# A change to a kernel

A Trainium2 kernel in Tile. Each change is traced through the code before it is run; then its result is given, and at the end why.

## The inputs

From the reference program:

~~~python
D_MODEL = 1024
BATCH = 1
SEQ = 256
DEPTH = 1
HG_HEADS = 4
HG_HEAD_K = 128
HG_HEAD_V = 128
HG_KEY = HG_HEADS * HG_HEAD_K
HG_VAL = HG_HEADS * HG_HEAD_V
GLA_HEADS = 4
GLA_HEAD_K = 64
GLA_HEAD_V = 128
GLA_KEY = GLA_HEADS * GLA_HEAD_K
GLA_VAL = GLA_HEADS * GLA_HEAD_V
GLA_GATE_RANK = 16
GLA_GATE_NORMALIZER = 16.0
MIX_WIDTH = HG_VAL + GLA_VAL
IN_SPLITS = (HG_KEY, HG_KEY, HG_VAL, HG_VAL, GLA_KEY, GLA_KEY, GLA_VAL, GLA_GATE_RANK, GLA_VAL)
IN_WIDTH = sum(IN_SPLITS)
CHUNK = 64
PEER_HEADS = 8
PEER_N_KEYS = 128
PEER_N_EXPERTS = PEER_N_KEYS * PEER_N_KEYS
PEER_QUERY_DIM = 256
PEER_HALF = PEER_QUERY_DIM // 2
PEER_TOPK = 16
PEER_BLOCK = 128
EPS = 1e-6
N_BRANCH = 4
BRANCH_W = D_MODEL // 2
DN_HEADS = 4
DN_DK = BRANCH_W // DN_HEADS
DN_DV = BRANCH_W // DN_HEADS
DN_CHUNK = 64
CONV_W = 4
GM_GROUPS = 4
GM_CH = BRANCH_W // GM_GROUPS
GM_CHUNK = 128
SW_HEADS = 8
SW_KV_HEADS = 2
SW_HD = BRANCH_W // SW_HEADS
SW_WINDOW = 128
SW_BLOCK = 128
MEM_LEN = 256
def setup_inputs(seed=0):
    out = dict(first_inputs(seed))
    for name, value in second_inputs(seed + 1).items():
        if name != "x":
            out[name + "_2"] = value
    return out
def setup_inputs(seed=0):
    import zlib
    import numpy as np
    out = dict(_drawn_inputs(seed))
    spreads = {}
    factors = {'hg_lower_logits': 4.292,
     'hg_norm_g': 3.03,
     'gla_norm_g': 2.877,
     'norm_mem_2': 6.334,
     'sinks_2': 120.897,
     'dn_norm_2': 4.532,
     'gm_norm_2': 8.0,
     'spatial_b_2': 5.462,
     'norm2_g': 2.878}
    for name, (base, spread) in spreads.items():
        noise = np.random.default_rng([zlib.crc32(name.encode()), seed]).standard_normal(out[name].shape)
        drawn = base * np.exp(spread * noise) if base else spread * noise
        out[name] = __import__('jax').numpy.asarray(drawn.astype(out[name].dtype))
    for name, factor in factors.items():
        out[name] = (out[name] * factor).astype(out[name].dtype)
    return out
~~~

## The kernel

This version passes the check below. Parts that the changes do not touch are left out, as marked.

~~~python
from contextlib import ExitStack
import numpy as np
import concourse.bass as bass
import concourse.tile as tile
from concourse import mybir
from concourse._compat import with_exitstack
F32 = mybir.dt.float32
F32R = mybir.dt.float32r
BF = mybir.dt.bfloat16
I32 = mybir.dt.int32
U32 = mybir.dt.uint32
AF = mybir.ActivationFunctionType
# ... lines 13 to 15 left out
P = 128
T = 256
NB = T // P
# ... lines 19 to 22 left out
AHEAD, LAG = (3, 4), (2, 3)
N_SLOT, N_PAIR = 28, 6
N_EARLY, N_LATE = 8, 4
# ... lines 26 to 29 left out
LEVELS = (1, 2, 4, 8, 16, 32, 64)
# ... lines 31 to 35 left out
(G_IN, G_V, G_G, G_OUT, G_Q, G_OUT2, G_MEM, G_QKV, G_SWQ, G_XMQ, Z_GU, Z_GV, G_AGAIN, Z_GZ, Z_SW, Z_XM, Z_DN, G_GATE,
 G_O2, G_END) = (0, 3, 5, 7, 9, 12, 15, 17, 20, 21, 22, 23, 24, 29, 30, 31, 32, 33, 45, 47)
AGAIN = G_AGAIN - G_QKV
STREAM = (*range(12), 7, 8, *range(12, 22), *range(15, 20), *range(22, 40))
SPLIT = ((G_IN, G_Q), (Z_GU, G_AGAIN), (Z_GZ, G_END))
UP_B, UP_C, UP_M, UP_A = 0, 1, 2, 3
def run(*gens):
    live = list(gens)
    while live:
        for g in list(live):
            try:
                next(g)
            except StopIteration:
                live.remove(g)
def weave(main, fill, rate):
    due, more, i = 0.0, True, 0
    for waits in main:
        if waits is True:
            next(fill)
            yield
            continue
        due += rate(i) if callable(rate) else rate
        i += 1
        while more and due >= 1.0:
            due -= 1.0
            try:
                next(fill)
            except StopIteration:
                more = False
        yield
    yield from fill
def pace(main, step, fills, gap):
    now, wake = 0.0, {f: 0.0 for f in fills}
    def go(f):
        try:
            r = next(f)
            wake[f] = now + (gap if r is None else step if r is True else r)
        except StopIteration:
            del wake[f]
    for waits in main:
        if waits is not True:
            now += step
        elif wake:
            now = max(now, min(wake.values()))
        for f in [f for f in wake if wake[f] <= now]:
            go(f)
    while wake:
        now = max(now, min(wake.values()))
        go(min(wake, key=wake.get))
def until(d, *keys):
    for _ in range(10000):
        if all(k in d for k in keys):
            return
        yield True
    raise KeyError(keys)
def together(*gens):
    live = list(gens)
    while live:
        said = []
        for g in list(live):
            try:
                said.append(next(g))
            except StopIteration:
                live.remove(g)
        if live:
            yield max((r for r in said if r), default=None)
def chain(*gens):
    for g in gens:
        yield from g
@with_exitstack
def kernel_body(ctx, tc, I, out, dbg=None):
    nc = tc.nc
    dbg = dbg or {}
    V, S, G, TE = nc.vector, nc.scalar, nc.gpsimd, nc.tensor
    cpool = ctx.enter_context(tc.tile_pool(name="consts", bufs=1))
    big = ctx.enter_context(tc.tile_pool(name="big", bufs=N_SLOT))
# ... lines 112 to 118 stand in the diff
        return big.tile([P, 1024], dt, tag="slot", name=name)
    def slot3(name, n, w=P, dt=F32):
        return slot(name, dt)[:, :n * w].rearrange("p (a b) -> p a b", b=w)
    def early3(name, n, w=P, dt=F32):
        t = early.tile([P, 1024], dt, tag="early", name=name)
        return t[:, :n * w].rearrange("p (a b) -> p a b", b=w)
    turn = {"at": 0, "ring": N_PAIR}
    def pair(name, dt=F32):
        k = turn["at"] % turn["ring"]
        turn["at"] += 1
# ... lines 129 to 136 stand in the diff
    raw, parts = {}, {}
    state = {"next": 0, "cut": 0, "depth": 8, "ahead": N_PAIR - 2, "share": 2}
    def is_split(i):
        return any(4 * a <= i < 4 * b for a, b in SPLIT)
    def chunks(t):
        return t.rearrange("p (c n) -> p c n", c=2)
# ... lines 143 to 149 stand in the diff
        S.copy(hi, x)
        (eng or V).tensor_tensor(out=lo, in0=x, in1=hi.bitcast(F32), op=OP.subtract)
# ... lines 152 to 158 stand in the diff
                    hi, lo = wp[:, :1024], wp[:, 1024:]
                cut(raw[i], hi, lo, eng or (G if state["pool"] and i % state["share"] == 0 else V))
                parts[i] = chunks(hi), chunks(lo)
        state["cut"] = max(state["cut"], min(n, state["next"]))
    def wt(g, c):
        i = 4 * g + c // 2
        load_to(i + 1 + state["depth"])
        cut_to(i + 1 + state["ahead"])
        return chunks(raw[i])[:, c % 2]
    def wt2(g, c):
        wt(g, c)
        return [p[:, c % 2] for p in parts[4 * g + c // 2]]
    xv = I["x"].rearrange("o (b p) d -> p (o b) d", p=P)
    xr = [slot(f"x{b}") for b in range(NB)]
    mats = cpool.tile([P, 4, P], F32, name="mats")
    ident, tri, low, up = [mats[:, i] for i in range(4)]
    chan = cpool.tile([P, C_END], F32, name="chan")
    lvl = cpool.tile([P, 7, P], F32, name="lvl")
    w_low = slot("w_low")
    w_glow, w_gup = w_low[:, :KC * 16].rearrange("p (c n) -> p c n", c=KC), w_low[:16, 512:768]
    rows = cpool.tile([P, R_END], F32, name="rows")
    nc.sync.dma_start(out=xr[0], in_=xv[:, 0])
    nc.sync.dma_start(out=mats, in_=I["mats"])
    nc.sync.dma_start(out=xr[1], in_=xv[:, 1])
    nc.sync.dma_start(out=chan, in_=I["chan"])
    load_to(4)
    nc.sync.dma_start(out=w_glow, in_=I["w_glow"].rearrange("p (c n) -> p c n", c=KC))
    nc.sync.dma_start(out=w_gup, in_=I["gla_w_gate_up"][0])
    load_to(6)
    nc.sync.dma_start(out=rows, in_=I["rows"][:, :R_END].to_broadcast([P, R_END]))
    load_to(8)
    nc.sync.dma_start(out=lvl, in_=I["lvl"])
    def row(i, name, queue=S):
        t = slot(name)
        queue.dma_start(out=t, in_=I["gains"][i:i + 1].to_broadcast([P, D]))
        return t
    one = cpool.tile([P, 1], F32, name="one")
    V.memset(one, 1.0)
    warm = cpool.tile([P, 1], F32, name="warm")
    S.activation(warm, one, AF.Exp)
    mhalf = cpool.tile([P, 1], F32, name="mhalf")
    V.memset(mhalf, -0.5)
    iota16 = cpool.tile([P, 16], BF, name="iota16")
    G.iota(iota16, pattern=[[1, 16]], base=0, channel_multiplier=0, allow_small_or_imprecise_dtypes=True)
    def bank(name, tag="pj"):
        return psum.tile([P, 512], F32, tag=tag, name=name)
    def bank4(name, tag="ps"):
        return bank(name, tag).rearrange("p (a b) -> p a b", b=P)
    def small(name, *shape, dt=F32, bufs=2):
        return work.tile([P, *shape], dt, tag=name, name=name, bufs=bufs)
    def rstd(ss, n, scale, name, eps=EPS):
        t = small(f"rsa{n}", n)
        V.tensor_scalar(t, ss, scale, eps, op0=OP.mult, op1=OP.add)
        r = small(f"rsb{n}", n)
        if state["pool"]:
            G.tensor_tensor(out=r, in0=t, in1=mhalf.to_broadcast([P, n]), op=OP.pow)
            return r
        ri, u = r.bitcast(I32), small(f"rsc{n}", n)
        V.tensor_single_scalar(ri, t.bitcast(I32), 1, op=OP.logical_shift_right)
        V.tensor_scalar(ri, ri, -1.0, float(0x5F3759DF), op0=OP.mult, op1=OP.add)
        for _ in range(3):
            V.scalar_tensor_tensor(u, r, -0.5, r, op0=OP.mult, op1=OP.mult)
            V.tensor_tensor(out=u, in0=u, in1=t, op=OP.mult)
            V.scalar_tensor_tensor(r, u, 1.5, r, op0=OP.add, op1=OP.mult)
        return r
    state.update(pool=True, pe=0.0)
    def pe(us):
        state["pe"] += us
    def row_rstd(x, width, name, junk=None):
        ss = small("ss", 1)
        j = slot(f"{name}_sq") if junk is None else junk
        S.activation(j[:, :width], x, AF.Square, accum_out=ss)
        return rstd(ss, 1, 1.0 / width, name)
    def rstd2(ss):
        t = small("rst2", 2)
        V.tensor_scalar(t[:, 0:1], ss[:, 0:1], ss[:, 1:2], EPS, op0=OP.add, op1=OP.add)
        G.tensor_tensor(out=t[:, 1:2], in0=t[:, 0:1], in1=mhalf, op=OP.pow)
        return t[:, 1:2]
    def halves_rstd(x, junk, adds, meanwhile=lambda: None):
        ss = small("ssh", 2)
        for nh in range(2):
            s = slice(nh * 512, (nh + 1) * 512)
            adds[nh](s)
            S.activation(junk[:, s], x[:, s], AF.Square, scale=D ** -0.5, accum_out=ss[:, nh:nh + 1])
        r = rstd2(ss)
        meanwhile()
        return r
    def transposed(x, put, n=KC, scale=None):
        for h in range(n // 4):
            pt = bank4("pt")
            for c in range(4):
                cc = 4 * h + c
                if scale is None:
                    TE.transpose(pt[:, c], x[:, cc * P:(cc + 1) * P], ident)
                else:
                    TE.matmul(pt[:, c], x[:, cc * P:(cc + 1) * P], scale, start=True, stop=True)
# ... lines 255 to 267 left out
        V.tensor_tensor(out=o, in0=pt, in1=gain[:, 4 * h:4 * h + 4, None].to_broadcast([P, 4, P]), op=OP.mult)
    def mm3(ps, first, second, start, stop):
        (fh, fl), (sh, sl) = first, second
        TE.matmul(ps, fh, sh, start=start, stop=False)
        TE.matmul(ps, fh, sl, start=False, stop=False)
        TE.matmul(ps, fl, sh, start=False, stop=stop)
    def proj_tok(g, xT, name, n=KC, c0=0, w0=0):
        ps = bank(name)
# ... lines 276 to 294 left out
    def scaled(x, name):
        xs = slot(f"{name}_s")
        r = row_rstd(x, D, name, xs)
        V.tensor_scalar(xs, x, r, None, op0=OP.mult)
# ... lines 299 to 301 left out
    xT = [early3(f"xT{b}", 8) for b in range(NB)]
    def norm1(b):
        tb = slice(b * P, (b + 1) * P)
        def put(h, pt):
# ... lines 306 to 308 left out
            else:
                for c in range(4):
                    S.activation(t[:, c], pt[:, c], AF.Copy, scale=chan[:, C_N1 + 4 * h + c:C_N1 + 4 * h + c + 1])
# ... lines 312 to 326 left out
    def bounds():
        V.tensor_tensor(out=lb[:, 0], in0=l0, in1=l1, op=OP.max)
        V.tensor_tensor(out=lb[:, 1], in0=l0, in1=lb[:, 0], op=OP.subtract)
        V.tensor_tensor(out=lb[:, 2], in0=l1, in1=lb[:, 0], op=OP.subtract)
        S.activation(lb[:, 1:3], lb[:, 1:3], AF.Exp)
        V.tensor_tensor(out=lb[:, 3], in0=lb[:, 1], in1=lb[:, 2], op=OP.add)
        V.reciprocal(lb[:, 4], lb[:, 3])
        V.tensor_tensor(out=fb, in0=lb[:, 2], in1=lb[:, 4], op=OP.mult)
        V.tensor_scalar(fb, fb, 0.5, None, op0=OP.mult)
        V.tensor_tensor(out=fa, in0=lb[:, 1], in1=lb[:, 4], op=OP.mult)
        V.tensor_tensor(out=fa, in0=fa, in1=fb, op=OP.add)
        V.tensor_scalar(nfb, fb, -1.0, None, op0=OP.mult)
        cut(w_glow, gls[0], gls[1])
    q1 = [early3(f"q1{b}", 6) for b in range(NB)]
    k1 = [early3(f"k1{b}", 6) for b in range(NB)]
    f1 = [early3(f"f1{b}", 6) for b in range(NB)]
    v1 = [slot3(f"v1{b}", 8) for b in range(NB)]
    og = [slot3(f"og{b}", 8) for b in range(NB)]
    def chan_pair(g, hh, name):
        ps = bank(name)
# ... lines 347 to 349 left out
    def by_block(ap, b):
        return ap.rearrange("p (j b t) -> p j b t", j=2, b=NB)[:, :, b]
    def front_chan():
        two = psum.tile([P, 2, 512], F32, tag="acc", bufs=1, name="hf")
# ... lines 354 to 357 left out
        for h in range(4):
            th = small("th", 512)[:, :T]
            S.activation(th, pss[h][:, :T], AF.Tanh, scale=0.5)
            for b in range(NB):
# ... lines 362 to 365 left out
        state["ahead"] = N_PAIR - 2
        ps = bank("glow")
        for c in range(KC):
            mm3(ps[:16, :T], [w[:, c] for w in gls], xT_all(c), c == 0, c == KC - 1)
        glow = slot("glow")[:16, :T]
        V.tensor_copy(glow, ps[:16, :T])
        for hh in range(2):
            ps = chan_pair(G_IN + 1, hh, "hq")
            th = small("th", 512)
            S.activation(th, ps, AF.Tanh, scale=0.5)
            ph = slot("ph")[:, :512]
            S.activation(ph, ps, AF.Copy, scale=0.5)
            for b in range(NB):
                V.scalar_tensor_tensor(q1[b][:, 2 * hh:2 * hh + 2], by_block(th, b), 1.0, by_block(ph, b),
                                       op0=OP.add, op1=OP.mult)
            if hh == 0:
# ... lines 382 to 384 left out
                za, zm = small("th", 512), slot("zm")[:, :512]
# ... lines 386 to 390 left out
                S.activation(za, za, AF.Exp, scale=-1.0)
                S.activation(za, za, AF.Ln, bias=one)
                V.tensor_tensor(out=zm, in0=zm, in1=za, op=OP.subtract)
                for b in range(NB):
                    S.activation(f1[b][:, 4:6], by_block(zm, b), AF.Exp, scale=1.0 / 16.0)
            yield
        ps = chan_pair(G_IN + 2, 0, "gq")
        for b in range(NB):
            S.activation(q1[b][:, 4:6], by_block(ps, b), AF.Copy, scale=64.0 ** -0.5)
        yield
        ps = chan_pair(G_IN + 2, 1, "gk")
        for b in range(NB):
            S.copy(k1[b][:, 4:6], by_block(ps, b))
        yield
    def gate_tok(dst, ps, gain):
        th = small("th", 512)
        S.activation(th, ps, AF.Tanh, scale=0.5)
        V.scalar_tensor_tensor(th, th, 1.0, ps, op0=OP.add, op1=OP.mult)
        V.tensor_tensor(out=dst, in0=th.rearrange("p (h d) -> p h d", h=4),
                        in1=gain[:, None, :].to_broadcast([P, 4, P]), op=OP.mult)
    def front_both(g, put):
        ps = [bank("vg") for _ in range(NB)]
        for c in range(KC):
            w = wt2(g, c)
            for b in range(NB):
                mm3(ps[b], xT_of(b)(c), w, c == 0, c == KC - 1)
            yield
        for b in range(NB):
# ... lines 419 to 430 left out
    G.memset(s1[:, 4:8], 0.0)
# ... lines 432 to 437 left out
    def mixer_levels(b, lag):
# ... lines 439 to 441 left out
        fill = G if b == 0 else V
# ... lines 443 to 473 left out
        for m in LEVELS:
            sh = [P, 6, P // (2 * m), m]
            (p0, p1), (s0, _) = halves(pfx, m), halves(sfx, m)
# ... lines 477 to 482 left out
            for _ in range(lag):
# ... lines 484 to 489 left out
        if b + 1 < NB:
# ... lines 491 to 515 left out
    def mixer_out(b):
        sc, ql, _ = mx[b]
        mix = slot("mix") if b else early.tile([P, 1024], F32, tag="early", name="mix")
# ... lines 519 to 529 left out
        if b:
            more_pairs()
            state["late"] = 1
# ... lines 533 to 556 left out
        for nh in range(2):
# ... lines 558 to 560 left out
            if b == 0:
                if nh == 0:
                    hn[b], score["ss"] = slot("hn0"), small("ssh", 2)
                S.activation(hn[b][:, nh * 512:(nh + 1) * 512], o, AF.Square, scale=D ** -0.5,
                             accum_out=score["ss"][:, nh:nh + 1])
                load_to(4 * G_Q + 2 + 2 * nh)
            yield
        dump("h1", xr[b], lambda d: d[b * P:(b + 1) * P])
    idx = [cpool.tile([P, 8, 16], I32, name=f"idx{b}") for b in range(NB)]
    gw = [cpool.tile([P, 8, 16], F32, name=f"gw{b}") for b in range(NB)]
# ... lines 571 to 578 left out
    def peer_norm(b):
        if b:
            hn[b] = slot(f"hn{b}")
# ... lines 582 to 594 left out
        V.max(out=vals[:, o], in_=src)
# ... lines 596 to 616 left out
        ps = [bank("pq"), bank("pq")]
# ... lines 618 to 626 left out
    def peer_select(b, h):
# ... lines 628 to 634 left out
        cand = small("cand", 16, 16, bufs=1)
        best, pos = small("best", 16), small("pos", 16, dt=U32)
        V.tensor_tensor(out=cand, in0=tv[:, 0, :, None].to_broadcast([P, 16, 16]),
                        in1=tv[:, 1, None, :].to_broadcast([P, 16, 16]), op=OP.add)
        flat = cand.rearrange("p a b -> p (a b)")
        tif = small("tif", 2, 16, dt=BF)
        def places(c0, c1):
# ... lines 642 to 648 left out
            oh = small("oh", 2, 16, 16, bufs=1, dt=BF)[:, :, :n]
# ... lines 650 to 654 left out
        top8(flat, best, pos, 0)
        V.tensor_copy(tif, ti)
        first = (b, h) == (0, 0)
        if first:
            places(0, 8)
        top8(flat, best, pos, 1)
        yield
        nm, es, ex = small("nm", 1), small("es", 1), small("ex", 16)
        S.activation(nm, best[:, 0:1], AF.Copy, scale=-1.0)
        S.activation(ex, best, AF.Exp, bias=nm, accum_out=es)
        places(8 if first else 0, 16)
        routed[b, h] = True
        yield
        V.reciprocal(es, es)
        V.tensor_scalar(gw[b][:, h], ex, es, None, op0=OP.mult)
        routed[b, h, "w"] = True
        yield
    def gather(b, h, s):
        t = pair("uv")
        G.indirect_dma_start(out=t, out_offset=None, in_=I["peer_uv"],
                             in_offset=bass.IndirectOffsetOnAxis(ap=idx[b][:, h, s:s + 1], axis=0))
        return t
    acc = {}
    all_slots = [(b, h, s) for b in range(NB) for h in range(8) for s in range(16)]
    def on_dve(b, h, s):
        if b and h == 0 and s < 2 or b == NB - 1 and h == 7 and s >= 8:
            return s % 2 == 0 or h == 0
        return s % 4 == 2 and "mixed" in score and 8 * b + h < 14
    def peer():
        n = len(all_slots)
        tiles, wv, dg, dve = {}, {}, {}, {}
        dots = diags = sums = 0
        for i in range(n + AHEAD[1] + LAG[1]):
            ahead, lag = AHEAD[state["late"]], LAG[state["late"]]
            state["left"] = n + ahead + lag - i
            if i < n:
                yield from until(routed, all_slots[i][:2])
                tiles[i] = gather(*all_slots[i])
            while dots < min(n, i - ahead + 1):
                b, h, s = all_slots[dots]
                t = tiles[dots][:, :D]
                V.scalar_tensor_tensor(t, t, 1.0, hn[b], op0=OP.mult, op1=OP.mult,
                                       accum_out=act[:, h, s:s + 1])
                yield from until(routed, (b, h, "w"))
                ge, wv[dots] = small("ge", 1), small("wv", 1, bufs=6)
                S.activation(ge, act[:, h, s:s + 1], AF.Gelu)
                S.activation(wv[dots], ge, AF.Copy, scale=gw[b][:, h, s:s + 1])
                dots += 1
            while diags < min(dots, i - ahead - lag + 3):
                dve[diags] = on_dve(*all_slots[diags])
                if not dve[diags]:
                    dg[diags] = small("dg", P, bufs=3)
                    S.activation(dg[diags], ident, AF.Copy, scale=wv[diags])
                diags += 1
            while sums < min(diags, i - ahead - lag + 1):
                b, h, s = x = all_slots[sums]
                t = tiles.pop(sums)[:, D:]
                if dve[sums]:
                    V.scalar_tensor_tensor(xr[b], t, wv[sums], xr[b], op0=OP.mult, op1=OP.add)
                else:
                    start = b not in acc
                    if start:
                        acc[b] = psum.tile([P, 2, 512], F32, tag="acc", bufs=1, name=f"acc{b}")
                    for nh in range(2):
# ... lines 719 to 732 stand in the diff
        for waits in main:
            if waits is True:
                if next(routes, True) is True:
                    next(others)
                continue
            due += rate(i)
            i += 1
            while due >= 1.0:
                due -= 1.0
                next(routes, None)
            credit = min(credit + SLOT_US - state["pe"], 2 * SLOT_US)
            state["pe"] = 0.0
            if credit > 0 and i >= wake and state["left"] > LAST:
                r = next(others, None)
                if r is not None and r is not True:
                    wake = i + r / SLOT_US
        yield from others
    def slow(us):
        return None if state["pool"] else us
    def last_out(b):
        x, junk, a, nf = xr[b], hn[b], acc[b], rowt["nf"]
        def add(s):
            V.tensor_tensor(out=x[:, s], in0=x[:, s], in1=a.rearrange("p a n -> p (a n)")[:, s], op=OP.add)
# ... lines 756 to 768 stand in the diff
        def put(h, pt):
            s = slice(4 * h, 4 * h + 4)
            gained(hT[b][:, s], pt, chan[:, C_NP:C_NP + 8], h)
            cut(hT[b][:, s], *[t[:, s] for t in hh2[b]])
        yield from transposed(x, put, scale=dr)
    def peer_out(b):
        V.tensor_tensor(out=xr[b], in0=xr[b], in1=acc[b].rearrange("p a n -> p (a n)"), op=OP.add)
        r = row_rstd(xr[b], D, "nf")
        yield
        V.scalar_tensor_tensor(xr[b], xr[b], r, rowt["nf"], op0=OP.mult, op1=OP.mult)
        dump("x2", xr[b], lambda d: d[b * P:(b + 1) * P])
        yield
    mem, mk, mv = {}, {}, {}
    def load_memory():
        for b in range(NB):
            mem[b] = slot(f"mem{b}")
            nc.sync.dma_start(out=mem[b], in_=I["mem"].rearrange("o (b p) d -> p (o b) d", p=P)[:, b])
    def memory():
        memT = []
        for b in range(NB):
            memT.append(slot3(f"memT{b}", 8))
            def put(h, pt):
                gained(memT[b][:, 4 * h:4 * h + 4], pt, chan[:, C_NM:C_NM + 8], h)
            ts = scaled(mem.pop(b), f"nm{b}")
            yield 8.0
            yield from transposed(ts, put)
        mk[0] = slot3("mk", 4, T)
        for b in range(NB):
            ps = bank("mk")
            for j in range(4):
                proj_chan(ps[:, j * P:(j + 1) * P], G_MEM, j, lambda c: memT[b][:, c])
                yield
            S.copy(mk[0][:, :, b * P:(b + 1) * P], ps.rearrange("p (j t) -> p j t", j=4))
        mv[0] = slot3("mv", 2, 512)
        for b in range(NB):
            ps = yield from proj_tok(G_MEM + 1, lambda c: memT[b][:, c], "mv")
            S.copy(mv[0][:, b], ps)
            yield
    hT, hh2 = {}, {}
    B2 = {}
    def pre2(b):
        hT[b] = slot3(f"hT{b}", 8)
        def put(h, pt):
            s = slice(4 * h, 4 * h + 4)
            gained(hT[b][:, s], pt, chan[:, C_NP:C_NP + 8], h)
        xs = scaled(xr[b], f"np{b}")
        yield slow(8.0)
        yield from transposed(xs, put)
    def pre2_cut(b):
        hh2[b] = slot3(f"hh{b}", 8, P, F32R), slot3(f"hl{b}", 8, P, F32R)
        cut(hT[b], *hh2[b])
    def h_of(b):
        return lambda c: hT[b][:, c]
    def h2_of(b):
        return lambda c: (hh2[b][0][:, c], hh2[b][1][:, c])
    tail3 = {}
    def qkv(b):
        qkvT = []
        for g in range(3):
            ps = bank("qkv")
            for cb in range(4):
                proj_chan(ps[:, cb * P:(cb + 1) * P], G_QKV + b * AGAIN + g, cb, h_of(b))
                yield
            yield
            raw_ = slot("qkvr")[:, :4 * (P + 3)].rearrange("p (a b) -> p a b", a=4)
# ... lines 834 to 838 left out
            if b + 1 < NB:
                tail3[b, g] = cpool.tile([P, 4, 3], F32, name=f"tail{b}{g}")
                V.tensor_copy(tail3[b, g], raw_[:, :, P:P + 3])
            dst = slot3(f"qkvT{b}{g}", 4)
            for cb in range(4):
                cw = chan[:, C_CW + 4 * (4 * g + cb):C_CW + 4 * (4 * g + cb) + 4]
                S.activation(dst[:, cb], raw_[:, cb, 0:P], AF.Copy, scale=cw[:, 0:1])
# ... lines 846 to 851 left out
            S.activation(th, dst, AF.Tanh, scale=0.5)
# ... lines 853 to 858 left out
        ps = bank("swk")
# ... lines 860 to 873 left out
        ps = bank(name)
# ... lines 875 to 879 left out
    def z_silu(z, name, bs=range(NB), gain=None):
        for b in bs:
# ... lines 882 to 887 left out
            else:
                th = small("th", 512)
                S.activation(th, ps, AF.Tanh, scale=0.5)
# ... lines 891 to 894 left out
    def delta_gates(b):
# ... lines 896 to 898 left out
        S.activation(nea, rows[:, R_AL:R_AL + 4], AF.Exp)
        V.tensor_tensor(out=z, in0=ba[:, 4:8], in1=rows[:, R_DT:R_DT + 4], op=OP.add)
        V.scalar_tensor_tensor(g, z, -1.0, z, op0=OP.mult, op1=OP.min)
        S.activation(g, g, AF.Exp)
        S.activation(g, g, AF.Ln, bias=one)
        r = small("dg_r", 8, 4)
        beta, gc, egc, ekd, dl, nbe, hb = [r[:, i] for i in range(7)]
        S.activation(beta, ba[:, 0:4], AF.Tanh, scale=0.5)
        yield 6.0
        V.scalar_tensor_tensor(g, z, 0.0, g, op0=OP.max, op1=OP.add)
        V.scalar_tensor_tensor(g, g, -1.0, nea, op0=OP.mult, op1=OP.mult)
        V.tensor_scalar(beta, beta, 0.5, 0.5, op0=OP.mult, op1=OP.add)
        yield
        ps = bank4("gc")
# ... lines 913 to 919 left out
        V.tensor_tensor(out=ekd, in0=ps[:, 0, 4:8], in1=gc, op=OP.subtract)
        S.activation(egc, gc, AF.Exp)
        S.activation(ekd, ekd, AF.Exp)
        V.tensor_scalar(hb, beta, 0.5, None, op0=OP.mult)
# ... lines 924 to 928 left out
        S.activation(dT, dT, AF.Exp)
        S.activation(dL, dL, AF.Exp, scale=-1.0)
        yield
        V.scalar_tensor_tensor(nbe, beta, -1.0, egc, op0=OP.mult, op1=OP.mult)
        V.tensor_tensor(out=dT, in0=dT, in1=tri[:, None, :].to_broadcast([P, 4, P]), op=OP.mult)
        V.tensor_tensor(out=dL, in0=dL, in1=low[:, None, :].to_broadcast([P, 4, P]), op=OP.mult)
        return beta, egc, ekd, nbe, hb, dT, dL
    st = {}
    def deltanet(b):
# ... lines 938 to 940 left out
        X = slot3("X", 8)
# ... lines 942 to 944 left out
        ps = bank4("l2p")
# ... lines 946 to 974 left out
        V.tensor_tensor(out=dT, in0=pq, in1=dT, op=OP.mult)
# ... lines 976 to 985 left out
        V.tensor_tensor(out=X[:, 4:8], in0=idb, in1=Lm, op=OP.subtract)
# ... lines 987 to 995 left out
        for i in range(2, 8):
# ... lines 997 to 1007 left out
            lo, hi = [h_[:, 0:4] for h_ in halves(X, LEVELS[i - 1])][0], [h_[:, 4:8] for h_ in halves(X, LEVELS[i - 1])][1]
            if i < 7:
# ... lines 1010 to 1013 left out
                V.tensor_tensor(out=lo, in0=lo, in1=halves(p2, LEVELS[i - 1])[0], op=OP.subtract)
# ... lines 1015 to 1023 left out
        for h in range(4):
            S.activation(R[:, h], pt[:, h], AF.Copy, scale=hb[:, h:h + 1])
        if b:
# ... lines 1027 to 1033 left out
            for h in range(4):
                V.scalar_tensor_tensor(R[:, h], ks[:, h], nbe[:, h:h + 1], R[:, h], op0=OP.mult, op1=OP.add)
                S.activation(qe[:, h], qs[:, h], AF.Copy, scale=egc[:, h:h + 1])
# ... lines 1037 to 1055 left out
        V.tensor_reduce(out=ss, in_=o[:, 4:8], axis=AX.X, op=OP.add)
        rs = rstd(ss, 4, 1.0 / P, "dn")
        yield
        y = slot(f"ya{b}")[:, :512]
# ... lines 1060 to 1063 left out
        if b + 1 < NB:
# ... lines 1065 to 1076 left out
            S.copy(st[0], ps)
            yield
    yT = {}
    def branch_T(n, b, z=None):
        yield from until(B2, ("y", n, b), (z, "of", b))
        y = B2["y", n, b]
        if z is not None:
            V.tensor_tensor(out=y, in0=y, in1=B2[z, "of", b], op=OP.mult)
        yield ZW
        dump("y" + "bcma"[n], y, lambda d: d[b * P:(b + 1) * P])
        t = slot3(f"yT{b}{n}", 8, P, F32R)
        parts_ = t[:, 0:4], t[:, 4:8]
        def put(h, pt):
            cut(pt, *parts_)
        yield from transposed(y, put, n=4)
        yT[b, n] = parts_
    def spatial_u(z, name, bs=range(NB)):
        for b in bs:
            if (name, 0) not in B2:
                B2[name, 0] = slot3(name, NB, 512)
            ps = yield from proj_tok(z, h2_of(b), "gm")
            S.activation(B2[name, 0][:, b], ps, AF.Gelu_apprx_tanh)
            B2[name, "of", b] = B2[name, 0]
            yield
    def spatial(b):
        yield from until(B2, ("gmv", "of", b))
        v = B2["gmv", 0][:, b]
        sq = small("th", 512)
        r = row_rstd(v, 512, "gm", sq)
        yield 10.0
        V.scalar_tensor_tensor(v, v, r, rowt["gm"], op0=OP.mult, op1=OP.mult)
        yield 8.0
        ps = bank4("sp")
        for g in range(4):
            TE.matmul(ps[:, g], B2["swT"][:, g], v[:, g * P:(g + 1) * P], start=True, stop=True)
        yield
        y = slot(f"yb{b}")[:, :512]
        for g in range(4):
            V.scalar_tensor_tensor(y[:, g * P:(g + 1) * P], ps[:, g], chan[:, C_SB + g:C_SB + g + 1],
                                   B2["gmu", 0][:, b, g * P:(g + 1) * P], op0=OP.add, op1=OP.mult)
        B2["y", UP_B, b] = y
        yield
    def sliding(b):
        yield from until(B2, ("swq", b))
        q = B2["swq", b]
        sc = slot3("sws", 8)
        upb = up[:, None, :].to_broadcast([P, 4, P]).bitcast(I32)
        for kv in range(2):
            p0, p1 = 64 * kv, 64 * kv + 64
            own = bank4("own")
            for g in range(4):
                TE.matmul(own[:, g], q[p0:p1, g], B2["swk", b][p0:p1], start=True, stop=True)
            prev = B2["neg"].to_broadcast([P, 4, P])
            if b:
                prev = bank4("prev")
                for g in range(4):
                    TE.matmul(prev[:, g], q[p0:p1, g], B2["swk", b - 1][p0:p1], start=True, stop=True)
            yield
            S.copy(sc[:, 4 * kv:4 * kv + 4], own)
            V.copy_predicated(sc[:, 4 * kv:4 * kv + 4], upb, prev)
        m, nm, es, su = [small(f"sw_{n}", 8) for n in ("m", "nm", "es", "su")]
        sk = rows[:, R_SK:R_SK + 8]
        sc_ = 64.0 ** -0.5
        V.tensor_reduce(out=m, in_=sc, axis=AX.X, op=OP.max)
# ... lines 1141 to 1151 stand in the diff
        yield slow(5.0)
        po = bank("swo", "ps")
        pTs = []
        for kv in range(2):
            pT = slot3("swpT", 8)
            pTs.append(pT)
            pt = bank4("swt")
            for g in range(4):
                TE.transpose(pt[:, g], sc[:, 4 * kv + g], ident)
            yield
            if b:
                V.tensor_tensor(out=pT[:, 0:4], in0=pt, in1=tri[:, None, :].to_broadcast([P, 4, P]), op=OP.mult)
                V.tensor_tensor(out=pT[:, 4:8], in0=pt, in1=low[:, None, :].to_broadcast([P, 4, P]), op=OP.mult)
            else:
                S.copy(pT[:, 0:4], pt)
        yield
        for kv, pT in enumerate(pTs):
            for g in range(4):
                o = po[:, (4 * kv + g) * 64:(4 * kv + g + 1) * 64]
                TE.matmul(o, pT[:, g], B2["swv", b][:, 64 * kv:64 * kv + 64], start=True, stop=not b)
                if b:
                    TE.matmul(o, pT[:, 4 + g], B2["swv", b - 1][:, 64 * kv:64 * kv + 64], start=False, stop=True)
        yield
        y = slot(f"yc{b}")[:, :512]
        V.tensor_tensor(out=y.rearrange("p (h d) -> p h d", h=8), in0=po.rearrange("p (h d) -> p h d", h=8),
                        in1=su[:, :, None].to_broadcast([P, 8, 64]), op=OP.mult)
        B2["y", UP_C, b] = y
        yield
    def memory_attn(b):
        yield from until(B2, ("xmq", b))
        q = B2["xmq", b]
        m, su = small("xm_m", 4), small("xm_s", 4)
        sc_ = float(P) ** -0.5
        pTs = []
        for hp in range(2):
            ps = bank("ms", "ps").rearrange("p (a b) -> p a b", a=2)
            for j in range(2):
                TE.matmul(ps[:, j], q[:, 2 * hp + j], mk[0][:, 2 * hp + j], start=True, stop=True)
            s = slot3("msc", 8)
            s, pT = s[:, 0:4].rearrange("p (j m) t -> p j (m t)", j=2), s[:, 4:8]
            pTs.append(pT)
            yield
            mm = m[:, 2 * hp:2 * hp + 2]
            V.tensor_reduce(out=mm, in_=ps, axis=AX.X, op=OP.max)
            V.tensor_scalar(mm, mm, -sc_, None, op0=OP.mult)
            for j in range(2):
                h = 2 * hp + j
                S.activation(s[:, j], ps[:, j], AF.Exp, scale=sc_, bias=m[:, h:h + 1], accum_out=su[:, h:h + 1])
            yield
            pt = bank4("mt")
            for j in range(4):
                TE.transpose(pt[:, j], s[:, j // 2, (j % 2) * P:(j % 2 + 1) * P], ident)
            yield
            S.copy(pT, pt)
        V.reciprocal(su, su)
        yield
        po = bank4("mo")
        for h in range(4):
            for j in range(2):
                TE.matmul(po[:, h], pTs[h // 2][:, 2 * (h % 2) + j], mv[0][:, j, h * P:(h + 1) * P],
                          start=j == 0, stop=j == 1)
        yield
        y = slot(f"ym{b}")[:, :512]
        V.tensor_tensor(out=y.rearrange("p (h d) -> p h d", h=4), in0=po,
# ... lines 1216 to 1219 left out
    def gate_proj(n):
        for b in range(NB):
            gates[b, n] = slot(f"gate{b}{n}")
        for nh in range(2):
            for b in range(NB):
                ps = yield from proj_tok(G_GATE + 3 * n + nh, h2_of(b), "gate")
                S.activation(gates[b, n][:, nh * 512:(nh + 1) * 512], ps, AF.Tanh, scale=0.5)
                yield
    mg = {}
    def merge(n):
        order = [(nh, b) for nh in range(2) for b in range(NB)] if n < 3 else [
            (nh, b) for b in range(NB) for nh in range(2)]
        for nh, b in order:
# ... lines 1233 to 1236 left out
            if n == 0:
                if nh == 0:
                    mg[b] = slot(f"mg{b}")
# ... lines 1240 to 1245 left out
    def finish_T(b):
        fin[b] = slot3(f"mh{b}", 8, P, F32R), slot3(f"ml{b}", 8, P, F32R)
        def put(h, pt):
            hi, lo = [t[:, 4 * h:4 * h + 4] for t in fin[b]]
            S.activation(hi, pt, AF.Copy, scale=0.5)
            V.scalar_tensor_tensor(lo, pt, 0.5, hi.bitcast(F32), op0=OP.mult, op1=OP.subtract)
        yield from transposed(mg[b], put)
    def finish(b):
        mh, ml = fin[b]
        o = slot(f"o{b}")
        ss = small("ssh", 2)
        for nh in range(2):
            ps = yield from proj_tok(G_O2 + nh, lambda c: (mh[:, c], ml[:, c]), "o2")
            S.activation(small("th", 512), ps, AF.Square, scale=D ** -0.5, accum_out=ss[:, nh:nh + 1])
# ... lines 1260 to 1262 left out
            V.tensor_tensor(out=o[:, s], in0=ps, in1=rowt["np"][:, s], op=OP.mult)
            yield
        for nh in range(2):
            s = slice(nh * 512, (nh + 1) * 512)
            V.scalar_tensor_tensor(o[:, s], o[:, s], r, xr[b][:, s], op0=OP.mult, op1=OP.add)
            nc.sync.dma_start(out=out[0][b * P:(b + 1) * P, s], in_=o[:, s])
        yield
    def both(f, *a, **k):
        for b in range(NB):
            yield from f(*a, b, **k)
    n0, n1 = norm1(0), norm1(1)
    for g, n in ((n0, 0), (n1, 0), (n0, 0), (n1, 1), (n0, 1), (n1, 2), (n0, 3), (n1, 4)):
        next(g, None)
        cut_to(n)
    run(n0, n1)
    bounds()
    state.update(ahead=3, share=3)
    run(front_chan())
    half_gains = rows[:, :R_AL].rearrange("p (a b) -> p a b", b=P)
    V.tensor_scalar(half_gains, half_gains, 0.5, None, op0=OP.mult)
    state.update(depth=7, ahead=3)
    run(weave(chain(front_v(0), front_v(1), front_gate(0)), mixer_levels(0, 2), 1.0))
    state["depth"] = 0
    load_to(4 * G_Q + 2)
    load_keys()
    rest = front_gate(1)
    def after(g, n, k):
        for h, m in ((g, n), (rest, k)):
            for _ in range(m):
                next(h, None)
    mo, pn = mixer_out(0), peer_norm(0)
    after(mo, 2, 2)
    run(mo)
    load_to(4 * G_Q + 6)
    after(pn, 1, 2)
    run(pn)
    first_scores()
    run(peer_select(0, 0), mixer_state(0))
    load_to(4 * G_Q + 8)
    state.update(pool=False, ahead=0, depth=2)
    def step(f, *a):
        f(*a)
        yield
    def block2_consts():
        rowt["nf"] = row(1, "row_nf")
        wsm = [slot3(f"wsm{i}", 3, 264) for i in range(3)]
        for c in range(KC):
            S.dma_start(out=wsm[c // 3][:, c % 3], in_=I["w_small"][:, c * 264:(c + 1) * 264])
        B2["w_small"] = wsm
        neg = cpool.tile([P, 1, 1], F32, name="neg")
        V.memset(neg, NEG)
        B2["neg"] = neg
        swT = slot3("swT", 4)
        S.dma_start(out=swT, in_=I["swT"].rearrange("p (g t) -> p g t", g=4))
        B2["swT"] = swT
    def mask_swT():
        swT = B2["swT"]
        V.tensor_tensor(out=swT, in0=swT, in1=tri[:, None, :].to_broadcast([P, 4, P]), op=OP.mult)
    def routes():
        for h in range(1, 8):
            if h >= 6:
                yield from until(score, "mixed")
            yield from peer_scores(0, h)
            yield from peer_select(0, h)
        for h in range(8):
# ... lines 1328 to 1334 stand in the diff
        for h in range(8):
            yield from until(score, (0, "of", h))
            yield from peer_scores(1, h)
            if h == 4:
                load_memory()
                yield from step(block2_consts)
            if h == 6:
                load_to(4 * G_MEM + 4)
        state["depth"] = 4
        yield from memory()
        yield from step(mask_swT)
        yield from until(routed, ("out", 0))
        yield 8.0
        yield from pre2(0)
        yield from small_proj(0)
        yield from qkv(0)
        yield from q_proj(G_SWQ, "swq", 0)
        yield from q_proj(G_XMQ, "xmq", 0)
        state["depth"] = 0
        yield from deltanet(0)
# ... lines 1355 to 1376 stand in the diff
        yield from q_proj(G_SWQ, "swq", 1)
        yield from q_proj(G_XMQ, "xmq", 1)
        yield from z_silu(Z_GZ, "zgm")
        yield from z_silu(Z_SW, "zsw")
        yield from z_silu(Z_XM, "zxm")
        yield from z_silu(Z_DN, "zdn", gain=rows[:, R_DN:R_DN + P])
        for n in range(3):
            yield from gate_proj(n)
            yield from merge(n)
        yield from gate_proj(3)
        turned, i = finish_T(0), 0
        for waits in merge(3):
            yield waits
            i += waits is not True
            if i > 6:
                next(turned, None)
        yield from turned
    def tail_rest():
        yield from sliding(1)
        yield from both(branch_T, UP_C, z="zsw")
        yield from memory_attn(1)
        yield from both(branch_T, UP_M, z="zxm")
    def tail_spatial(b):
        yield from spatial(b)
        yield from branch_T(UP_B, b, "zgm")
    def tail_delta():
        yield from deltanet(1)
        yield from both(branch_T, UP_A, z="zdn")
    rowt["np"] = row(2, "row_np", nc.sync)
    nc.sync.dma_start(out=rowt["gm"], in_=I["rows"][:, R_GM:R_GM + 512].to_broadcast([P, 512]))
    pace(tail_main(), 1.4, (tail_delta(), tail_spatial(0), tail_spatial(1), tail_rest()), 2.2)
    run(finish(0), finish_T(1))
    run(finish(1))
def pack(inputs):
    a = {k: np.asarray(v) for k, v in inputs.items()}
    f = np.float32
    def tiles(w):
        k, n = w.shape
        return (w.reshape(k // 256, 2, P, n // 512, 512).transpose(3, 0, 2, 1, 4)
                .reshape(-1, P, 1024))
    w = a["w_in"][0]
    w2 = a["w_in_2"][0]
    o = np.concatenate([[0], np.cumsum([512, 512, 512, 512, 256, 256, 512, 16, 512])])
    hq, hf, hi, hg, gq, gk, gv, gl, gg = [w[:, o[i]:o[i + 1]] for i in range(9)]
    o = np.concatenate([[0], np.cumsum([1536, 512, 4, 4, 1024, 512, 512, 128, 128, 512, 512, 512, 4096])])
    dq, dz, db, da, guv, gz, sq, sk, sv, sz, xq, xz, gt = [w2[:, o[i]:o[i + 1]] for i in range(13)]
    main = np.concatenate([hf, hq, gq, gk, hi, gv, hg, gg], 1)
    wq = a["peer_w_q"][0]
    sq = sq.reshape(D, 2, 4, 64).transpose(0, 2, 1, 3).reshape(D, 512)
    main2 = np.concatenate([dq, sq, xq, guv, gz, sz, xz, dz], 1)
    up = a["w_up_2"][0]
    wts = [tiles(main), tiles(a["w_out"][0]), tiles(wq), tiles(a["w_mem_kv_2"][0]), tiles(main2)]
    for n in (1, 2, 3, 0):
        wts += [tiles(gt[:, 1024 * n:1024 * (n + 1)]), tiles(up[n])]
    wts += [tiles(a["w_out_2"][0])]
    def kmajor(m):
        k, n = m.shape
        return np.ascontiguousarray(m.reshape(k // P, P, n).transpose(1, 0, 2).reshape(P, -1))
    def cols(v):
        return v.reshape(-1, P).T
    chan = np.concatenate([
        cols(a["norm1_g"][0]), cols(a["norm_pre_2"][0]), cols(a["norm_mem_2"][0]), cols(a["gla_b_gate"][0]),
        cols(a["hg_lower_logits"]),
        a["conv_w_2"][0].reshape(4, 12, P).transpose(2, 1, 0).reshape(P, 48),
        a["spatial_b_2"][0].T], 1)
# ... lines 1442 to 1475 left out
~~~

## The check

Each version is built for the chip and then run in the instruction-level simulator with its race detector on. The run must end, and the outputs must be finite and agree with the reference within bounds. A version can fail by a data race, a semaphore race, a deadlock, NaN or inf, wrong values, a read of memory that it has not written, or a refusal by the build. The simulator fills memory that was never written with NaN and refuses most reads of bytes that still belong to an earlier tile. Tile gives a tile its slot at its first write; tiles of one tag take their slots in the order in which the code first writes them, while other ready work may be reordered; a deadlock over slots is found when the kernel is built.

## Change 1, to the kernel above

~~~diff
--- before.py
+++ after.py
@@ -112,7 +112,7 @@
     pairs = ctx.enter_context(tc.tile_pool(name="pairs", bufs=N_PAIR))
     work = ctx.enter_context(tc.tile_pool(name="work", bufs=2))
     psum = ctx.enter_context(tc.tile_pool(name="psum", bufs=3, space=PSUM))
-    first, late = ctx.enter_context(ExitStack()), {}
+    first, second, late = ctx.enter_context(ExitStack()), ctx.enter_context(ExitStack()), {}
     early = first.enter_context(tc.tile_pool(name="early", bufs=N_EARLY))
     ctx.enter_context(tc.manual_schedule())
     def slot(name, dt=F32):
@@ -129,8 +129,12 @@
         return (pairs if k < N_PAIR else late["pairs"]).tile([P, 2048], dt, tag="pair", name=name)
     def more_pairs():
         first.close()
-        late["pairs"] = ctx.enter_context(tc.tile_pool(name="late", bufs=N_LATE))
+        late["pairs"] = second.enter_context(tc.tile_pool(name="late", bufs=N_LATE))
         turn.update(at=N_PAIR, ring=N_PAIR + N_LATE)
+    def more_weights():
+        second.close()
+        late["weights"] = ctx.enter_context(tc.tile_pool(name="tail", bufs=2 * N_LATE))
+        turn.update(at=0, ring=N_PAIR)
     def dump(name, ap, view):
         if name in dbg:
             nc.sync.dma_start(out=view(dbg[name]), in_=ap)
@@ -143,7 +147,10 @@
     def load_to(n, queue=nc.sync):
         while state["next"] < min(n, 4 * G_END):
             i = state["next"]
-            raw[i] = slot(f"w{i}")
+            if "weights" in late:
+                raw[i] = late["weights"].tile([P, 1024], F32, tag="tail", name=f"w{i}")
+            else:
+                raw[i] = slot(f"w{i}")
             queue.dma_start(out=raw[i], in_=I["wts"][4 * STREAM[i // 4] + i % 4])
             state["next"] += 1
     def cut(x, hi, lo, eng=None):
@@ -152,7 +159,7 @@
     def cut_to(n, eng=None):
         for i in range(state["cut"], min(n, state["next"])):
             if is_split(i):
-                if i // 4 in (Z_GV, G_O2 + 1):
+                if i // 4 in (Z_GU, G_O2 + 1):
                     hi, lo = slot(f"wh{i}", F32R), slot(f"wl{i}", F32R)
                 else:
                     wp = pair(f"wp{i}", F32R)
@@ -719,14 +726,13 @@
                         TE.matmul(acc[b][:, nh], dg[sums], t[:, nh * 512:(nh + 1) * 512],
                                   start=start, stop=h == 7 and s == 15)
                     pe(1.8)
-                if b == NB - 1 and h == 7 and 8 <= s < 12:
-                    load_to(4 * Z_GU + 2 * (s - 7), S)
                 if b and h == 0 and s == 1:
                     run(peer_out(b - 1))
                     routed["out", b - 1] = True
                 sums += 1
-            if n <= i < n + 4:
-                cut_to(4 * Z_GU + 1 + i - n, G if i % 2 else V)
+            if n - 10 <= i < n - 2 and i % 2 == 0:
+                cut_to(4 * Z_GU + 1 + (i - n + 10) // 2, V)
+                load_to(4 * Z_GV + (i - n + 8) // 2)
             yield
     def gathers(main, routes, rate, others):
         credit, due, i, wake, state["pe"] = 0.0, 0.0, 0, 0.0, 0.0
@@ -756,13 +762,11 @@
         def scale(s):
             V.scalar_tensor_tensor(x[:, s], x[:, s], r, nf[:, s], op0=OP.mult, op1=OP.mult)
         r = halves_rstd(x, junk, (add, add))
-        cut_to(4 * Z_GV + 1, G)
-        yield
-        r2 = halves_rstd(x, junk, (scale, scale), lambda: cut_to(4 * Z_GV + 2, V))
+        yield
+        r2 = halves_rstd(x, junk, (scale, scale))
         dump("x2", x, lambda d: d[b * P:(b + 1) * P])
         dr = small("dg", P, bufs=3)
         V.tensor_scalar(dr, ident, r2, None, op0=OP.mult)
-        cut_to(4 * Z_GV + 4, G)
         yield
         hT[b] = slot3(f"hT{b}", 8)
         hh2[b] = slot3(f"hh{b}", 8, P, F32R), slot3(f"hl{b}", 8, P, F32R)
@@ -1141,11 +1145,14 @@
         V.scalar_tensor_tensor(m, m, sc_, sk, op0=OP.mult, op1=OP.max)
         V.tensor_scalar(nm, m, -1.0, None, op0=OP.mult)
         V.tensor_tensor(out=es, in0=sk, in1=m, op=OP.subtract)
-        S.activation(es, es, AF.Exp)
-        yield
+        if state["pool"]:
+            S.activation(es, es, AF.Exp)
+        yield
+        if not state["pool"]:
+            S.activation(es, es, AF.Exp)
         for h in range(8):
             S.activation(sc[:, h], sc[:, h], AF.Exp, scale=sc_, bias=nm[:, h:h + 1], accum_out=su[:, h:h + 1])
-            if h % 2:
+            if h % 2 and state["pool"] or h == 7:
                 yield
         V.tensor_tensor(out=su, in0=su, in1=es, op=OP.add)
         V.reciprocal(su, su)
@@ -1328,7 +1335,7 @@
             yield from peer_select(1, h)
     def shadow():
         yield from rest
-        yield from mixer_levels(1, 3)
+        yield from mixer_levels(1, 4)
         yield from mixer_out(1)
         score["mixed"] = True
         yield from peer_norm(1)
@@ -1355,22 +1362,24 @@
         yield from together(sliding(0), memory_attn(0))
         pre2_cut(0)
     state["late"] = 0
-    run(gathers(peer(), routes(), lambda i: 0.75 if i < 12 else 0.6 if i < 100 else 0.36, shadow()))
+    run(gathers(peer(), routes(), lambda i: 0.75 if i < 12 else 0.58 if i < 100 else 0.36, shadow()))
     state["pool"] = True
     rowt["gm"] = slot("row_gm")[:, :512]
     state["share"] = SHARE
+    more_weights()
     state["ahead"] = -1
-    lo, sp = last_out(1), chain(spatial_u(Z_GU, "gmu", [0]), spatial_u(Z_GV, "gmv", [0]))
+    lo, sp = last_out(1), spatial_u(Z_GU, "gmu", [0])
     next(lo)
-    for _ in range(4):
+    for _ in range(3):
         next(sp)
     next(lo)
-    for _ in range(2):
-        next(sp)
-    run(lo, sp)
-    state.update(depth=4, ahead=3)
+    run(sp)
+    load_to(4 * Z_GV + 4)
+    run(lo)
+    state.update(depth=2 * N_LATE - 1, ahead=3)
+    load_to(4 * G_AGAIN + 2 * N_LATE - 2)
     run(spatial_u(Z_GU, "gmu", [1]))
-    run(spatial_u(Z_GV, "gmv", [1]))
+    run(spatial_u(Z_GV, "gmv"))
     def tail_main():
         yield from small_proj(1)
         yield from qkv(1)
~~~

### Trace

1. Hunks in order.
 - New ExitStack `second`. `late` moves into it.
 - `more_weights` closes `second`, opens pool `tail` (8 × 4 KiB), and sets `turn` to `at=0, ring=6`.
 - `load_to` takes tag `tail` once that pool exists.
 - `cut_to`: Z_GU's halves go to `slot` tiles. Z_GV's go to `pair`.
 - `peer`: the loads at s 8..11 and the cuts after n are replaced by cuts and loads at i = n-10, n-8, n-6, n-4.
 - `last_out` loses its cuts.
 - `sliding`: Exp and yields move.
 - `mixer_levels(1, 4)`, rate 0.58.
 - Driver: `more_weights`, `sp` only for Z_GU, `depth` 7, `ahead` 3, Z_GV run for both blocks.

2. Pool space. `early` was 8 × 4 = 32 KiB, `late` 4 × 8 = 32 KiB, and `tail` is 8 × 4 = 32 KiB. `first` is closed before `late` opens, and `second` is closed before `tail` opens. The sum is unchanged, so the build has the room.

3. Does anything still use a `late` pair tile after `second.close()`? The gathers end in `run(gathers(...))`, where `tiles.pop(sums)` consumes every one. The cuts at n-10..n-4 have `i // 4 == Z_GU`, so they use `slot(f"wh{i}")`, not pairs. Nothing printed afterwards names an old pair.

4. Are Z_GU's weights loaded before they are cut? n = 256. Take the worst case, `next` = 88 at i = 246.
 - i = 246: `cut_to(89)` is capped by `min(n, next)` and cuts nothing. `load_to(92 + (-2)//2 = 91)` loads 88..90.
 - i = 248: `cut_to(90)` cuts 88 and 89, `load_to(92)`.
 - i = 250: `cut_to(91)`, `load_to(93)`.
 - i = 252: `cut_to(92)`, `load_to(94)`.
 All four parts exist before `spatial_u(Z_GU, "gmu", [0])`. There `ahead=-1` makes `cut_to(i)`, which adds nothing. A missing part would be a KeyError, and it does not arise.

5. Slot pressure here: 8 slots of halves and 2 raw tiles of Z_GV. The old code held raw tiles of Z_GU and Z_GV, then 8 halves of Z_GV with raw tiles besides. The total over 28 cannot be formed from printed lines, but the growth is small.

6. `last_out`: first `next` does `halves_rstd(add)` and yields, the second makes `dr` and yields, and `run(lo)` transposes. `hh2[1]` is made before `spatial_u(Z_GU, "gmu", [1])`. `hh2[0]` comes from `pre2_cut(0)` in `shadow`, drained by `yield from others`. Names are written before use.

7. Tail pool count. `load_to(96)` puts 94 and 95 there; `load_to(4*24 + 6 = 102)` adds 96..101, eight in all. For Z_GV, i = 95 asks for `load_to(103)`. Tiles 94 and 95 have been read by `cut_to(96)` at i = 92, so one frees. In `qkv(1)`, cb = 0 reaches i = 99 and asks up to 106 while 96..99 are needed for cb = 1..3. The excess loads wait on the sync queue alone. The matmuls they wait for need only tiles 96..99, already loaded, so this wait resolves.

8. `sliding`: with `pool` True, the Exp of `es` comes before the yield as before. With False it comes after the yield, still before `su + es`. `es` is its own tile. The condition `h % 2 and pool or h == 7` only changes yields. The order between `es` and `su + es` is by data.

9. Pair tiles in the tail. Old code: ring = 6 + 4 = 10 during `tail_main`. New code: `turn.update(at=0, ring=N_PAIR)`, so 6, while `ahead=3` stays. Does a split group used by two blocks fit? `z_silu` runs `for b in bs`, and `gate_proj` runs `proj_tok` for b = 0 then b = 1 on the same group. Let the group's tiles be 4g..4g+3. During b = 0, `wt` at c = 6 has i = 4g+3 and calls `cut_to(4g+7)`. Cuts exist for 4g..4g+6, seven pairs. Tile 4g is read again by b = 1 at c = 0 and 1, so it is not released. The seventh `wp` has no buffer.

10. What waits? The first write of the seventh pair is `S.copy(hi, x)` in `cut`. ScalarE issues in written order under `tc.manual_schedule()`, so everything later on S waits behind it. The `lo` subtract follows on V or G and waits for `hi`, holding that queue too. Release needs TensorE to reach b = 1's c = 0, 1 matmuls. TensorE too issues in written order under `tc.manual_schedule()`, so every PE instruction issued in between must be able to run.

11. What is issued in between? After the cut come b = 0's c = 6, 7 matmuls, a yield of `proj_tok` (its body is left out; the driver's `next(sp)` counts suggest a few yields per projection), the Tanh evacuation on S, the yield in `gate_proj`, and then b = 1. `pace` advances 1.4 per yield and wakes each of four fills about every 2.2. So about one round of fills lands in that window.

12. Can a fill put an S or V result, then a PE use of it, in that window? `tail_delta` is `deltanet(1)`, a long chain: `V.tensor_tensor(out=lo, ...)`, then matmuls on X, then the next level. It also has `S.activation(R[:, h], ...)` feeding matmuls. `memory_attn(1)` has `S.activation(s[:, j], ...)` then `TE.transpose`. `transposed` evacuates through `cut`, whose `S.copy` must free a PSUM bank. Such a PE instruction waits for S or V; S waits for the seventh pair; the pair waits for a later PE instruction. That is a cycle.

13. Does the early phase refute this? `front_both` loops c outside and both blocks inside, so a tile is finished in one visit and 4 in flight fit in 6. The Z_GV run is also safe: 4 pairs, since tiles 96.. are not split, and no fills. The cycle needs Z_GZ onward (29..) together with fills. There are four z groups, then gate and up groups. Most of `deltanet(1)` comes after `qkv(1)`, so it overlaps these windows. `z_silu`'s remaining lines and `proj_tok` are left out, so a guard there is not visible.

14. Weighing. Space, names, load order and the tail pool close. The one shortage is seven pairs against six, where the former ring gave ten. With fills woven between the two visits to a group, in-order queues close a cycle at some window. The forecast is a deadlock over slots, found at the build. The remaining doubt is the unseen yields and whether any fill step lands S/V before PE in a window.

Verdict before the run: it deadlocks (chance of passing: 40 in 100).

### Result

The version deadlocked.

~~~text
DeadlockException: Deadlock detected!
Tile wp126_7532 (needed by I-7533, InstTensorCopy from kernel.py::157) is waiting for a slot of tag 'pair' of pool 'pairs' (bufs=6); all of that tag's slots are held by wp120_7375, wp121_7388, wp122_7401, wp123_7473, wp124_7492, wp125_7512.
Tile w134_7663 (needed by I-7664, InstDMACopy from kernel.py::154) is waiting for a slot of tag 'tail' of pool 'tail' (bufs=8); all of that tag's slots are held by w126_7399, w127_7471, w128_7490, w129_7510, w130_7530, w131_7625, w132_7638, w133_7651.
Tile swt_7560 (needed by I-7561, InstMatmult from kernel.py::1167) is waiting for a slot of tag 'ps' of pool 'psum' (bufs=3); all of that tag's slots are held by LT_7542, pt_7552, swt_7525.
If the tiles on a line above must be live at the same time, raise bufs= for their tag or give some of them another tag.
  line 1481, in kernel: with tile.TileContext(nc) as tc:
~~~

## Trying a fix

Step 9 found this fault: wp120 to wp125 are the six `pairs` buffers, and wp126, written by `S.copy(hi, x)`, is the seventh. Group 30 supplies wp120 to wp123 for both blocks. The `turn` reset to six clashes with `ahead=3`; `ahead=2` keeps the lookahead inside the ring.

~~~diff
--- before.py
+++ after.py
@@ -1377,5 +1377,5 @@
     load_to(4 * Z_GV + 4)
     run(lo)
-    state.update(depth=2 * N_LATE - 1, ahead=3)
+    state.update(depth=2 * N_LATE - 1, ahead=2)
     load_to(4 * G_AGAIN + 2 * N_LATE - 2)
     run(spatial_u(Z_GU, "gmu", [1]))
~~~

At tile 4g+3 the cuts now end at 4g+5, so six pairs cover a group visited twice, `gate_proj` included. In the z and gate groups cut 4g+6 comes with the next group, after tile 4g's last read. The held `tail` and `ps` slots look like followers of the blocked copy. No space is added. Unseen `merge` lines, or a hidden fault in `tail` or `slot`, remain the risk. Chance of passing: 84 in 100.

The patched version passed the check.

The pass confirms that a lookahead of two leaves no deadlock over slots and exposes no further fault under the check; it does not prove `merge`, whose lines are partly left out, for other settings, and the patched version was not run on a chip. The patch cures the fault, giving up one cut of lookahead in the tail; `gate_proj` shares the setting. That Z_SW serves both blocks from one group rests partly on left-out lines of `z_silu`.

## Why change 1 failed

The code and the message give the rule: the tiles of a group read twice plus the cuts made ahead must fit the ring wherever TensorE, before the second reads that free a tile, must issue work that depends on an instruction queued behind the waiting `S.copy` or its subtract. Four tiles and three ahead make seven. Before the change, `N_PAIR + N_LATE` gave a ring of ten, which left room for them.

On a chip. The build stops while the instructions are being ordered, so no program exists and nothing reaches a chip.

The trace in hindsight. The forecast was right. Steps 9 and 10 decided it, and both hold. Step 12 left open which PE work would stall, naming `deltanet(1)`, `memory_attn` and `transposed`; the message shows a waiting transpose of `sliding`, which runs in the same fills. Steps 11 and 13 rested on left-out lines of `proj_tok` and `z_silu`. The result settles that no hidden guard prevents the cycle and that fill work does land in a window. The patched version passed with the shorter lookahead alone, so the tail pool and the PSUM banks needed no change of their own.

To carry over. When a change shrinks a ring of prefetched tiles, count the tiles live at the last chunk of a group that is read twice, prefetch included, against the new ring. If they do not fit and the engines issue in written order under `tc.manual_schedule()`, check whether TensorE work issued before the second reads depends on an instruction queued behind the blocked write or its subtract; if it does, the wait closes a cycle.
